# A change to a kernel

A Trainium2 kernel in raw Bass. Each change is traced through the code before it is run; then its result is given, and at the end why.

## The inputs

From the reference program:

~~~python
D_MODEL = 1024
BATCH = 1
SEQ = 256
DEPTH = 2
N_EVEN = (DEPTH + 1) // 2
N_ODD = DEPTH // 2
EPS = 1e-6
NEG = -1e30
FORCE_SCORE = 1e9
Q_BLOCK = 128
FOX_HEADS = 8
FOX_DH = 64
GDN_HEADS = 4
GDN_DH = 128
GDN_CONV = 4
GDN_CHUNK = 64
NSA_HEADS = 8
NSA_KV_HEADS = 2
NSA_GROUP = NSA_HEADS // NSA_KV_HEADS
NSA_DH = 64
CMP_LEN = 32
CMP_STRIDE = 16
CMP_HIDDEN = 256
SLC_LEN = 64
SLC_TOPK = 16
WINDOW = 512
GLA_HEADS = 4
GLA_DK = 64
GLA_DV = 128
GLA_GATE_RANK = 16
GLA_TAU = 16.0
GLA_CHUNK = 64
REL_BUCKETS = 32
REL_MAX_DIST = 128
N_EXPERTS = 64
TOP_K = 6
D_EXPERT = 256
D_SHARED = 256
N_GROUPS = 8
TOPK_GROUPS = 4
ROUTE_SCALE = 2.5
MOE_BLOCK = 128
FOX_W = FOX_HEADS * FOX_DH
GDN_W = GDN_HEADS * GDN_DH
NSA_W = NSA_HEADS * NSA_DH
NSA_KV_W = NSA_KV_HEADS * NSA_DH
GLA_KW = GLA_HEADS * GLA_DK
GLA_W = GLA_HEADS * GLA_DV
EV_SIZES = (FOX_W, FOX_W, FOX_W, FOX_HEADS, 3 * GDN_W, GDN_HEADS, GDN_HEADS, GDN_W)
EV_IN = sum(EV_SIZES)
OD_IN = sum(OD_SIZES)
F32 = jnp.float32
~~~

The reference program's inputs, by name, type and shape:

~~~text
x: float32 [1, 256, 1024]
c: float32 [1, 1024]
ada_w: float32 [2, 1024, 6144]
ada_b: float32 [2, 6144]
norm_mix: float32 [2, 1024]
norm_ffn: float32 [2, 1024]
rel_bias: float32 [32, 8]
ev_w_in: float32 [1, 1024, 3600]
ev_w_out: float32 [1, 1024, 1024]
fox_fb: float32 [1, 8]
fox_qn: float32 [1, 64]
fox_kn: float32 [1, 64]
gdn_conv: float32 [1, 4, 1536]
gdn_a_log: float32 [1, 4]
gdn_dt_bias: float32 [1, 4]
gdn_on: float32 [1, 128]
od_w_in: float32 [1, 1024, 2856]
od_w_out: float32 [1, 1024, 1024]
nsa_qn: float32 [1, 64]
nsa_kn: float32 [1, 64]
nsa_pos: float32 [1, 2, 32, 64]
nsa_cmp_w1: float32 [1, 2, 2048, 256]
nsa_cmp_w2: float32 [1, 2, 256, 64]
gla_wg_up: float32 [1, 16, 256]
gla_bg: float32 [1, 256]
gla_on: float32 [1, 128]
moe_router: float32 [2, 1024, 64]
moe_bias: float32 [2, 64]
moe_wg: float32 [2, 64, 1024, 256]
moe_wu: float32 [2, 64, 1024, 256]
moe_wd: float32 [2, 64, 256, 1024]
sh_wg: float32 [2, 1024, 256]
sh_wu: float32 [2, 1024, 256]
sh_wd: float32 [2, 256, 1024]
~~~

## The kernel

This version passes the check below. Parts that the changes do not touch are left out, as marked.

~~~python
import math
from contextlib import ExitStack
import numpy as np
import concourse.bass as bass
from concourse import mybir
F32 = mybir.dt.float32
F32R = mybir.dt.float32r
ALU = mybir.AluOpType
ACT = mybir.ActivationFunctionType
AX = mybir.AxisListType
P = 128
D = 1024
T = 256
NT = T // P
# ... lines 15 to 20 left out
FH, FDH = 8, 64
GH, GD = 4, 128
NH, NDH, NKV = 8, 64, 2
CMP_LEN, CMP_STRIDE = 32, 16
NCMP = (T - CMP_LEN) // CMP_STRIDE + 1
ROW = 2 * T
CHID = 256
LH, LDK, LDV, LRANK = 4, 64, 128, 16
TAU = 16.0
BUCKETS, MAXDIST = 32, 128
E, TOPK, GROUPS, TOPG = 64, 6, 8, 4
# ... lines 32 to 34 left out
SLOTS = 3
# ... lines 36 to 44 left out
EV_SMALL = FH + 2 * GH
OD_TOK = 2 * NKV * NDH + LH * LDV
OD_GATES = 3 * NH
EV_TILES = 24
OD_TILES = 18
# ... lines 50 to 64 left out
EPS1, EPS64, EPS128, ONE, ZERO = range(5)
SML, SMALLW = columns([
    ("sml", 2 * 16), ("logf", 16), ("gate", 8), ("z", 32), ("lg", 32), ("beta", 8), ("be", 8), ("gc", 8),
    ("ngc", 8), ("eg", 8), ("ea", 4), ("kdc", 16), ("mx", 12), ("nmx", 12), ("rs", 12), ("rg", 12),
    ("ngate", 48), ("chid", 120), ("kcn", 16), ("csq", 16), ("crms", 16),
    ("m8", 128), ("gs", 16), ("g8", 16), ("e8", 16), ("gm", 16), ("left", 4), ("wsum", 4)])
def constants():
# ... lines 72 to 77 left out
    put("ones", np.ones((P, P)))
    put("bd", (i // 64 == j // 64) * 1.0)
    put("tri", (same & (i <= j)) * 1.0)
    put("ntri", np.concatenate([(i <= j) * -1.0, -np.ones((P, P))], 1))
# ... lines 82 to 90 left out
    exact = BUCKETS // 2
    n = np.maximum(dist, 0)
    large = exact + (np.log(np.maximum(n, 1).astype(np.float32) / np.float32(exact))
                     / np.float32(math.log(MAXDIST / exact)) * np.float32(BUCKETS - exact)).astype(np.int32)
    bucket = np.where(n < exact, n, np.minimum(large, BUCKETS - 1))
    oh = np.zeros((BUCKETS + 1, 512), np.float32)
    oh[bucket, np.arange(512)] = 1.0
    oh[BUCKETS] = np.where(dist < 0, NEG, 0.0)
    put("ohr", oh)
    put("ohf", oh[:, ::-1])
    q = np.arange(T).reshape(NT, P).T
    end = np.arange(NCMP) * CMP_STRIDE + CMP_LEN - 1
    put("cmask", (end[None, None, :] <= q[:, :, None]).reshape(P, -1) * 1.0)
    put("eps", np.tile(np.array([[EPS, 64 * EPS, 128 * EPS, 1.0, 0.0, 0, 0, 0]]), (P, 1)))
# ... lines 105 to 112 stand in the diff
def width_of(name):
    if name == "in0.0":
        return KT * (FH * FDH + EV_SMALL)
# ... lines 116 to 122 left out
def program(nc, xT_in, par_in, cst_in, mix_in, moe_in, outT):
    with ExitStack() as ctx:
# ... lines 125 to 127 left out
        def S(name):
            if name not in sems:
                sems[name] = ctx.enter_context(nc.semaphore(name))
            return sems[name]
        bank = [ctx.enter_context(nc.psum_tensor(f"bank{i}", [P, 512], F32)) for i in range(8)]
# ... lines 133 to 138 left out
        yT = sb("yT", [P, KT, T])
# ... lines 140 to 142 left out
        rms = sb("rms", [P, T])
        relrow = sb("relrow", [NH, 512])
        relc = sb("relc", [P, NT, NCMP, NH])
# ... lines 146 to 150 left out
        feat = mb("feat", [P, EV_TILES, T])
# ... lines 152 to 160 left out
        def sl(name, shape):
            lo, hi = SML[name]
            letters = "abcd"[:len(shape)]
            dims = " ".join(letters)
            return small[:, lo:hi].rearrange(f"p ({dims}) -> p {dims}", **dict(zip(letters, shape)))
# ... lines 166 to 168 left out
        qpad = blocks(0, (FH, T))
# ... lines 170 to 172 left out
        conv = blocks(20, (12, T))
        frms = blocks(32, (8, T))
        squares = blocks(40, (8, T))
# ... lines 176 to 183 left out
        orms = blocks(40, (GH, T))
# ... lines 185 to 191 left out
        nrms = blocks(32, (6, T))
# ... lines 193 to 198 left out
        kcn = sl("kcn", (16,))[:, 0:NCMP]
        csq = sl("csq", (16,))[:, 0:NCMP]
# ... lines 201 to 217 left out
        rel_dram = nc.dram_tensor("rel_rows", [NH, P * (ROW + 1)], F32)
        def pr(name, a=0, b=None):
            lo, hi = PAR[name]
            return par[:, lo + a:(hi if b is None else lo + b)]
        def cs(name, a=0, b=None):
            lo, hi = CST[name]
            return cst[:, lo + a:(hi if b is None else lo + b)]
        def eps(k):
            return cs("eps", k, k + 1)
        ident, ones = cs("ident"), cs("ones")
# ... lines 228 to 230 left out
        for key in order:
            slot = n_load % SLOTS
            if key[0] == "experts":
                first = [landed[(n_load + e) % SLOTS] + 16 * (e // SLOTS + 1) for e in range(E)]
                place[key] = (n_load, first)
# ... lines 236 to 242 left out
        def piece_split(layer, x, c):
            value = 4 * x + 1 if x == 0 and c == 0 else 4 * x + (0, 2, 3, 5)[c]
# ... lines 245 to 251 stand in the diff
        @block.sync
        def _(sp):
# ... lines 254 to 257 left out
            def released(key, e=0):
# ... lines 259 to 266 left out
                if name.startswith("in0"):
                    return ("tok_ready", 1) if s == 0 else ("feat_ready", 6 * s)
                if name.startswith("in1"):
                    return [("tok_half", 1), ("tok_ready", 2)][s] if s < 2 else ("feat_ready", EV_TILES + 6 * (s - 1))
# ... lines 271 to 316 left out
            for key in order:
                if key == ("mix", "out0.0"):
                    sp.wait_ge(S("rel_copied"), 2)
                    dst = bass.AP(rel_dram, 0, [[P * (ROW + 1), NH], [ROW + 1, P], [1, ROW]])
                    sp.dma_start(dst, relrow[:, :].unsqueeze(1).to_broadcast([NH, P, ROW])
                                 ).then_inc(S("rel_stored"), 16)
                if key == ("mix", "in1.3"):
                    sp.wait_ge(S("rel_stored"), 16)
                    sp.wait_ge(S("x_added"), 2 * KT)
                    for t in range(NT):
                        src = bass.AP(rel_dram, 255 - P * t, [[ROW, P], [P * (ROW + 1), NH], [1, T]])
# ... lines 328 to 337 left out
        def _(pe):
            def mm(out, lhsT, rhs, start, stop):
                return pe.matmul(out, lhsT, rhs, start=start, stop=stop)
            def tr(out, in_):
                return pe.transpose(out, in_, ident)
            def full(key):
                n, value = place[key]
                pe.wait_ge(S(f"slot_full{n % SLOTS}"), value)
# ... lines 346 to 355 stand in the diff
                                  k == 0, k == KT - 1)
                last.then_inc(S("ada_used"), 1)
            def mod_columns(i):
                pe.wait_ge(S("mod_row"), 2 * (i + 1))
                for m in range(6):
                    last = pe.transpose(mod_banks(i)[1][:, 400 + m:401 + m], modrow[0:1, m * P:(m + 1) * P],
                                        ident[0:1, 0:1])
                last.then_inc(S("mod_turned"), 1)
            def feature_sum(n):
                pe.wait_ge(S("sq_ready"), n)
                for k in range(KT):
                    last = mm(bank[4][:, 0:T], ones, yT[:, k, :], k == 0, k == KT - 1)
# ... lines 368 to 373 left out
            def project_features(w, tiles, j0, first_tile):
                for m in range(tiles):
                    j = j0 + m
                    if j >= 3:
                        pe.wait_ge(S("feat_copied"), first_tile + j - 2)
# ... lines 379 to 381 left out
                    last.then_inc(S("feat_ready"), 1)
# ... lines 383 to 395 left out
            def head_sums(weights, sq, tiles, banks):
                for b in range(tiles // 2):
                    last = mm(bank[banks[b]][:, :], weights, sq[:, 2 * b:2 * b + 2, :], True, True)
                return last
# ... lines 400 to 418 left out
            def moe(layer):
                feature_sum(2 * layer + 2)
                pe.wait_ge(S("h_ready"), 2 * layer + 2)
                for t in range(NT):
                    for k in range(KT):
                        last = mm(bank[6][:, t * E:(t + 1) * E], hT[:, k, t * P:(t + 1) * P],
                                  pr("router")[:, (layer * KT + k) * E:(layer * KT + k + 1) * E],
# ... lines 426 to 445 left out
                    step(x)
                step(X - 1, last_expert=True)
# ... lines 448 to 457 stand in the diff
            project_tokens(w, 0, FH * FDH, [bank[0][:, :], bank[1][:, :]])
# ... lines 459 to 478 stand in the diff
            def fox_scores(u):
                h, qt = units[u]
# ... lines 481 to 484 left out
                mm(s[:, 0:keys], qpad[:, h, qt * P:(qt + 1) * P], feat[:, 4 + h // 2, 0:keys], True, False)
                mm(s[:, qt * P:(qt + 1) * P], ident, cs("maskq"), False, False)
                last = mm(s[:, 0:keys], logf[:, 0, h:h + 1].to_broadcast([P, P]), cs("ntri")[:, 0:keys],
                          False, qt == 0)
                if qt:
                    last = mm(s[:, P:2 * P], logf[:, 1, h:h + 1].to_broadcast([P, P]), cs("ntri")[:, 0:P],
                              False, True)
                last.then_inc(S("fox_s"), 1)
            def fox_turn(u):
                h, qt = units[u]
                pe.wait_ge(S("fox_p"), u + 1)
                if u >= 2:
                    pe.wait_ge(S("fox_pT"), u - 1)
# ... lines 498 to 500 left out
            def fox_values(u):
                h, qt = units[u]
                pe.wait_ge(S("fox_pT"), u + 1)
# ... lines 504 to 509 left out
            for u in range(len(units) + 2):
                if u < len(units):
                    fox_scores(u)
                if 1 <= u <= len(units):
# ... lines 514 to 525 stand in the diff
            pe.wait_ge(S("gdn_g"), 1)
            for t in range(NT):
                last = mm(bank[6][:, t * GH:(t + 1) * GH], cs("tri"), gate[:, t, :], True, True)
            last.then_inc(S("gdn_cum"), 1)
            pe.wait_ge(S("gdn_qk"), 4)
            pe.wait_ge(S("gdn_rms"), 4)
            pe.wait_ge(S("fox_o"), 4)
            for t in range(NT):
                for h in range(GH):
                    cols = slice(h * P, (h + 1) * P)
                    g = gate[:, t, h:h + 1].to_broadcast([P, P])
                    mm(bank[3 * t][:, cols], g, cs("tri"), True, True)
                    mm(bank[3 * t + 1][:, cols], g, cs("tri"), True, False)
                    mm(bank[3 * t + 1][:, cols], ident, cs("mpos"), False, True)
                    mm(bank[3 * t + 2][:, cols], g, cs("tri"), True, False)
                    last = mm(bank[3 * t + 2][:, cols], ident, cs("mneg"), False, True)
            last.then_inc(S("gdn_gb"), 1)
            pe.wait_ge(S("gdn_gc"), 2)
            for t in range(NT):
                for h in range(GH):
                    k = feat[:, 12 + h, t * P:(t + 1) * P]
# ... lines 547 to 549 left out
            for t in range(NT):
                for h in range(GH):
                    k = feat[:, 12 + h, t * P:(t + 1) * P]
                    mm(bank[t][:, h * P:(h + 1) * P], k, feat[:, 8 + h, t * P:(t + 1) * P], True, True)
                    tr(bank[2 + t][:, h * P:(h + 1) * P], k)
                    last = tr(bank[4 + t][:, h * P:(h + 1) * P], feat[:, 16 + h, t * P:(t + 1) * P])
# ... lines 556 to 586 left out
            pe.wait_ge(S("mod_copied"), 15)
# ... lines 588 to 593 left out
            for n in range(NCH):
# ... lines 595 to 610 left out
                for h in range(GH):
                    o = bank[3][:, h * CHUNK:(h + 1) * CHUNK]
                    if n:
                        mm(o, state[:, h, :], feat[:, 8 + h, t * P + c0:t * P + c0 + CHUNK], True, False)
# ... lines 615 to 617 left out
            for b in range(2):
                last = mm(bank[5 + b][:, :], ones, osq[:, 2 * b:2 * b + 2, :], True, True)
            last.then_inc(S("og_ss"), 1)
            pe.wait_ge(S("og_rms"), 2)
            mod_rows(15)
            mod_columns(15)
# ... lines 624 to 633 left out
                last = mm(bank[7][0:LRANK, 0:T], w[:, k, OD_GATES:OD_GATES + LRANK], hT[:, k, :],
                          k == 0, k == KT - 1)
            last.then_inc(S("tok_ready"), 1)
# ... lines 637 to 642 stand in the diff
                          pr("wg_up")[0:LRANK, :], True, True)
            last.then_inc(S("gla_z"), 1)
            pe.wait_ge(S("cmp_blk"), 8)
            for kv in range(2):
                w = full(("mix", f"cmp.{kv}"))
                for ht in range(2):
                    for l in range(16):
                        last = mm(bank[2 + kv][:, ht * 32:ht * 32 + 2 * NCMP],
# ... lines 651 to 653 left out
            for kv in range(2):
                w = full(("mix", f"cmp.{kv}"))
                pe.wait_ge(S("cmp_a"), kv + 1)
                if kv == 0:
                    for n, (ht, g) in enumerate([(a, b) for a in range(2) for b in range(2)]):
                        c = 16 * CHID + (ht * 2 + g) * P
                        last = mm(bank[2][:, 256:256 + NCMP], w[:, c:c + P],
                                  chid[:, kv, ht, g * NCMP:(g + 1) * NCMP], n == 0, n == 3)
                else:
                    for g in range(NKV):
                        for ht in range(2):
                            c = 16 * CHID + ht * NDH
                            last = mm(bank[3][0:NCMP, 256 + g * NDH:256 + (g + 1) * NDH],
# ... lines 667 to 676 stand in the diff
            pe.wait_ge(S("cmp_kv"), 3)
            pe.wait_ge(S("nsa_rms"), 4)
            pe.wait_ge(S("gla_zc"), 1)
            nunits = [(h0 + i, qt) for h0 in range(4) for qt in range(NT) for i in (0, 4)]
            def nsa_scores(u):
# ... lines 682 to 685 left out
                q = qpad[:, h, qt * P:(qt + 1) * P]
                for br in range(2):
                    mm(bank[u % 2][:, br * T:br * T + keys], q, feat[:, 4 + br, 0:keys], True, True)
                if u:
                    pe.wait_ge(S("nsa_b"), 2 * u)
                mm(bank[6][:, 0:NCMP], q, kcn[:, :], True, True).then_inc(S("nsa_s"), 1)
            def nsa_turn(u):
# ... lines 693 to 702 left out
                tr(bank[7][0:NCMP, 0:P], nprob[u % 2][:, 512:512 + NCMP]
                   ).then_inc(S("nsa_turned"), 1)
            def nsa_values(u):
# ... lines 706 to 711 left out
                mm(out, vcpad[0:NCMP, g, :], nprobT[u % 2][0:NCMP, 512:512 + P], g == 0, False)
# ... lines 713 to 728 left out
            for f in range(2):
                for t in range(NT):
                    last = mm(bank[0][:, (f * NT + t) * P:(f * NT + t + 1) * P], loga[:, t, f * P:(f + 1) * P],
                              cs("tri"), True, True)
# ... lines 733 to 763 left out
            for b in range(2):
                last = mm(bank[1 + b][:, :], ones, osq[:, 2 * b:2 * b + 2, :], True, True)
            last.then_inc(S("og_ss"), 1)
            out_projection(1)
# ... lines 768 to 774 stand in the diff
                if name is None:
                    count[0] += 1
                    ins.then_inc(S("act_chain"), 1)
                    sc.wait_ge(S("act_chain"), count[0])
                else:
# ... lines 780 to 799 stand in the diff
                    sc.wait_ge(S("mod_turned"), i)
                for half, b in enumerate(mod_banks(i)):
                    copy(modrow[0:1, half * SC // 2:(half + 1) * SC // 2], b[0:1, 0:SC // 2], "mod_row")
            def moe(layer):
# ... lines 804 to 806 left out
                def high(x, c, k, step=None):
# ... lines 808 to 815 left out
                    copy(piece[c][0][:, :], w, "hi_ready")
                def silu(x, ft):
                    sc.wait_ge(S("gu_ready"), x * 2 + (gu0 + ft + 1))
                    act(silu_g[:, ft, :], bank[4 + ft][:, 0:T], ACT.Silu, "silu_ready")
# ... lines 820 to 832 left out
                rms_root(2 * layer + 2)
# ... lines 834 to 837 left out
                copy(h2[0][:, :, :], hT[:, :, :], "h_high")
# ... lines 839 to 845 left out
                copy(wTs[:, :], bank[7][0:E, 0:T], "route_copied")
# ... lines 847 to 854 left out
                for x in range(TAIL, X):
                    step(x, x, has_next=x + 1 < X, has_after=x + 2 < X)
# ... lines 857 to 863 stand in the diff
            sc.wait_ge(S("tok_ready"), 1)
            for t in range(NT):
                v = bank[t][:, :].rearrange("p (h d) -> p h d", d=FDH)
# ... lines 867 to 884 stand in the diff
                    sc.wait_ge(S("fox_nmax"), u + 1)
                    if u >= 2:
                        sc.wait_ge(S("fox_turned"), u - 1)
                    act(prob[u % 2][:, 0:keys], bank[u % 2][:, 0:keys], ACT.Exp, "fox_exp",
                        bias=sl("nmx", (12,))[:, u % 2:u % 2 + 1], accum_out=sl("rs", (12,))[:, u % 2:u % 2 + 1])
                if u >= 1:
                    keys = P * ((u - 1) // 2 % 2 + 1)
                    sc.wait_ge(S("fox_turned"), u)
# ... lines 893 to 914 stand in the diff
            act(sl("eg", (8,)), gc, ACT.Exp, "gdn_eg")
            sc.wait_ge(S("gdn_gb"), 1)
            for t in range(NT):
                act(Eb[:, t, :, :].rearrange("p a b -> p (a b)"), bank[3 * t][:, :], ACT.Exp, "gdn_decay")
                for h in range(GH):
                    i, cols = t * GH + h, slice(h * P, (h + 1) * P)
                    act(Dm[:, t, h, :], bank[3 * t + 1][:, cols], ACT.Exp, "gdn_decay", scale=-1.0,
                        bias=gc[:, i:i + 1])
                    act(DT[:, t, h, :], bank[3 * t + 2][:, cols], ACT.Exp, "gdn_decay", bias=ngc[:, i:i + 1])
            sc.wait_ge(S("gdn_at"), 1)
            for t in range(NT):
                copy(AT[:, t, :, :].rearrange("p a b -> p (a b)"), bank[6 + t][:, :], "gdn_atc")
            for lv in range(1, len(LEVELS)):
# ... lines 928 to 930 left out
                for t in range(NT):
                    copy(Pm[:, t, :, :].rearrange("p a b -> p (a b)"), bank[t][:, :], "inv_pc")
                if lv <= 4:
                    mod_evac(10 + lv)
            sc.wait_ge(S("gdn_uw"), 1)
            for t in range(NT):
                copy(wT[:, t, :, :].rearrange("p a b -> p (a b)"), bank[t][:, :], "gdn_uwc")
            for n in range(NCH):
                sc.wait_ge(S("gdn_o"), n + 1)
# ... lines 940 to 948 stand in the diff
            sc.wait_ge(S("pads_zero"), 5)
            sc.wait_ge(S("tok_ready"), 2)
            for t in range(NT):
                v = bank[t][:, 0:2 * NKV * NDH].rearrange("p (b g d) -> p b g d", b=2, g=NKV)
                for g in range(NKV):
                    copy(nvpad[:, t, :, g, g * NDH:(g + 1) * NDH], v[:, :, g, :], "tok_copied")
                copy(toks[:, t, 0:256], bank[t][:, 256:512], "tok_copied")
                copy(toks[:, t, 256:512], bank[2 + t][:, 0:256], "tok_copied")
            copy(lgT[0:LRANK, :], bank[7][0:LRANK, 0:T], "tok_copied")
# ... lines 958 to 964 stand in the diff
                sc.wait_ge(S("cmp_h"), kv + 1)
                h = bank[2 + kv][:, 0:64].rearrange("p (a b) -> p a b", a=2)[:, :, 0:NKV * NCMP]
                act(chid[:, kv, :, :], h, ACT.Silu, "cmp_a")
            sc.wait_ge(S("cmp_o"), 1)
            copy(kcn, bank[2][:, 256:256 + NCMP], "cmp_kv")
            sc.wait_ge(S("cmp_o"), 2)
# ... lines 971 to 981 stand in the diff
                    keys, c = P * (u // 2 % 2 + 1), 3 * (u % 2)
                    nm, rs = sl("nmx", (12,)), sl("rs", (12,))
                    sc.wait_ge(S("nsa_nmax"), u + 1)
                    act(nprob[u % 2][:, 512:512 + NCMP], nprob[u % 2][:, 512:512 + NCMP], ACT.Exp, "nsa_exp",
                        bias=nm[:, c:c + 1], accum_out=rs[:, c:c + 1])
                    for br in range(2):
                        p = nprob[u % 2][:, br * T:br * T + keys]
                        act(p, p, ACT.Exp, "nsa_exp", bias=nm[:, c + br + 1:c + br + 2],
                            accum_out=rs[:, c + br + 1:c + br + 2])
                if u >= 1:
# ... lines 992 to 997 left out
                    copy(dst, src, "nsa_pT")
                    copy(nprobT[v % 2][0:NCMP, 512:512 + P], bank[7][0:NCMP, 0:P], "nsa_pT")
                if u >= 4 and u % 4 == 0 and u < units:
                    sc.wait_ge(S("nsa_pv"), u)
                    copy(yT[:, u // 4 - 1, :], bank[4 + (u // 4 - 1) % 2][:, 0:T], "nsa_o")
            sc.wait_ge(S("nsa_pv"), units)
            copy(yT[:, 3, :], bank[5][:, 0:T], "nsa_o")
            sc.wait_ge(S("gla_Gc"), 1)
            act(EG, G, ACT.Exp, "gla_exp")
            act(EnG, G, ACT.Exp, "gla_exp", scale=-1.0)
            sc.wait_ge(S("gla_dG"), 1)
            act(edG, edG, ACT.Exp, "gla_exp")
            for b in range(2):
                act(feat[:, 10 + 2 * b:12 + 2 * b, :], feat[:, 10 + 2 * b:12 + 2 * b, :], ACT.Silu, "gla_silu")
            for n in range(NCH):
                sc.wait_ge(S("gla_o"), n + 1)
# ... lines 1014 to 1022 stand in the diff
            count = [0]
            def chain(ins):
                count[0] += 1
                ins.then_inc(S("vec_chain"), 1)
                ve.wait_ge(S("vec_chain"), count[0])
            def sig(ins, name):
                ins.then_inc(S(name), 1)
            def mod_add(i):
                ve.wait_ge(S("mod_turned"), i + 1)
                sig(ve.tensor_tensor(mod[:, 6 * i:6 * i + 6], mod_banks(i)[1][:, 400:406],
                                     pr("ada_b")[:, 6 * i:6 * i + 6], ALU.add), "mod_copied")
            def norm(n):
                layer, half = (n - 1) // 2, (n - 1) % 2
                for b in range(4):
                    x2 = xT[:, 2 * b:2 * b + 2, :]
                    last = ve.tensor_tensor(yT[:, 2 * b:2 * b + 2, :], x2, x2, ALU.mult)
                    if b < 3:
# ... lines 1040 to 1048 stand in the diff
                ve.wait_ge(S("rms_root"), n)
                for k in range(KT):
                    chain(ve.scalar_tensor_tensor(hT[:, k, :], xT[:, k, :], gain[:, k:k + 1], rms[:, :],
# ... lines 1052 to 1066 left out
            def pick(v, thr, k, n, out, buf):
                eq, gt, run = buf[0][:, :, 0:n], buf[1][:, :, 0:n], [buf[2][:, :, 0:n], buf[3][:, :, 0:n]]
                left = sl("left", (NT, 2))[:, :, 0:1]
# ... lines 1070 to 1072 left out
                chain(ve.tensor_scalar(left, left, -1.0, float(k), ALU.mult, ALU.add))
# ... lines 1074 to 1083 left out
            def routing(layer):
                ve.wait_ge(S("score_ready"), layer + 1)
                bias = pr("e_bias")[:, layer * E:(layer + 1) * E]
# ... lines 1087 to 1179 left out
            def square(out, in_, name):
                sig(ve.tensor_tensor(out, in_, in_, ALU.mult), name)
            def output_norm(layer, on, silu_first):
                for b in range(2):
                    square(osq[:, 2 * b:2 * b + 2, :], og[:, 2 * b:2 * b + 2, :], "og_sq")
                ve.wait_ge(S("og_rms"), 2 * (layer + 1))
                for b in range(2):
                    r = orms[:, 2 * b:2 * b + 2, :]
                    o = og[:, 2 * b:2 * b + 2, :]
                    chain(ve.scalar_tensor_tensor(o, o, on, r, ALU.mult, ALU.mult))
                    sig(ve.tensor_tensor(yT[:, 4 + 2 * b:6 + 2 * b, :], o,
                                         feat[:, silu_first + 2 * b:silu_first + 2 * b + 2, :], ALU.mult), "y_ready")
# ... lines 1192 to 1194 left out
            z, lg = sl("z", (NT, EV_SMALL)), sl("lg", (NT, EV_SMALL))
            ve.wait_ge(S("tok_copied"), 6)
            sig(ve.tensor_tensor(z[:, :, 0:FH], sml[:, :, 0:FH],
                                 pr("fox_fb").unsqueeze(1).to_broadcast([P, NT, FH]), ALU.add), "z_ready")
            sig(ve.tensor_tensor(z[:, :, FH:FH + GH], sml[:, :, FH:FH + GH],
                                 pr("dt_bias").unsqueeze(1).to_broadcast([P, NT, GH]), ALU.add), "z_ready")
            sig(ve.tensor_copy(z[:, :, FH + GH:EV_SMALL], sml[:, :, FH + GH:EV_SMALL]), "z_ready")
            for b in range(4):
# ... lines 1203 to 1209 stand in the diff
                    src, dst = feat[:, 8 + j, 0:T - tap], conv[:, j, tap:T]
                    if tap == 0:
                        chain(ve.tensor_scalar(dst, src, w, None, ALU.mult))
                    elif tap < 3:
# ... lines 1214 to 1219 stand in the diff
            sig(ve.tensor_tensor(logf, logf, lg[:, :, 0:FH], ALU.subtract), "logf_ready")
            chain(ve.tensor_scalar(gate, z[:, :, FH:FH + GH], 0.0, None, ALU.max))
            chain(ve.tensor_tensor(gate, gate, lg[:, :, FH:FH + GH], ALU.add))
# ... lines 1223 to 1235 stand in the diff
                    keys, c = P * (u // 2 % 2 + 1), u % 2
                    ve.wait_ge(S("fox_s"), u + 1)
                    chain(ve.reduce_max(mx[:, c:c + 1], bank[c][:, 0:keys], AX.X))
# ... lines 1239 to 1241 left out
                if u >= 1:
                    keys, c = P * ((u - 1) // 2 % 2 + 1), (u - 1) % 2
                    ve.wait_ge(S("fox_exp"), u)
# ... lines 1245 to 1262 stand in the diff
            sig(ve.tensor_copy(gc, bank[6][:, 0:8]), "gdn_gc")
            sig(ve.tensor_scalar(ngc, bank[6][:, 0:8], -1.0, None, ALU.mult), "gdn_gc")
            ve.wait_ge(S("gdn_eg"), 1)
            ve.wait_ge(S("beta_ready"), 1)
            chain(ve.tensor_tensor(be, beta, sl("eg", (8,)), ALU.mult))
# ... lines 1268 to 1274 left out
            kdc = sl("kdc", (2, 8))
# ... lines 1276 to 1279 left out
            ve.wait_ge(S("fox_pv"), 4 * FH // 2)
# ... lines 1281 to 1284 left out
            for t in range(NT):
# ... lines 1286 to 1291 left out
                q = feat[:, 8:12, t * P:(t + 1) * P]
                sig(ve.tensor_tensor(q, q, Eb[:, t, :, :], ALU.mult), "gdn_qd")
            ve.wait_ge(S("gdn_qk"), 4)
# ... lines 1295 to 1338 left out
            ve.wait_ge(S("gdn_silu"), 8)
            output_norm(0, pr("gdn_on"), 20)
            mod_add(15)
# ... lines 1342 to 1344 left out
            ve.wait_ge(S("feat_copied"), EV_TILES + 6)
            for b in range(3):
                f = feat[:, 2 * b:2 * b + 2, :]
                square(yT[:, 2 * b:2 * b + 2, :], f, "nsa_sq")
            ve.wait_ge(S("feat_copied"), EV_TILES + OD_TILES)
            for kv in range(2):
                for g in range(NKV):
                    for s in range(2):
                        rows = slice(64 * s, 64 * s + 64)
                        src = feat[rows, 14 + 2 * kv + g, 16 * s:16 * s + 16 * NCMP].rearrange(
                            "p (n l) -> p l n", l=16)
                        pos = pr("pos")[rows, 16 * kv:16 * kv + 16].unsqueeze(2).to_broadcast([64, 16, NCMP])
                        sig(ve.tensor_tensor(blk[rows, kv, :, g * NCMP:(g + 1) * NCMP], src, pos, ALU.add),
                            "cmp_blk")
            ve.wait_ge(S("gla_z"), 1)
            sig(ve.tensor_tensor(lz, bank[0][:, :].rearrange("p (a b) -> p a b", a=NT),
                                 pr("bg").unsqueeze(1).to_broadcast([P, NT, 256]), ALU.add), "gla_zc")
            ve.wait_ge(S("gla_lg"), 1)
# ... lines 1363 to 1378 stand in the diff
            units = [(h0 + i, qt) for h0 in range(4) for qt in range(NT) for i in (0, 4)]
            ngate = sl("ngate", (NT, OD_GATES))
            for u in range(len(units) + 1):
                if u < len(units):
                    h, qt = units[u]
                    keys, c = P * (qt + 1), 3 * (u % 2)
                    p = nprob[u % 2][:, 0:512].rearrange("p (b k) -> p b k", b=2)[:, :, 0:keys]
                    pc = nprob[u % 2][:, 512:512 + NCMP]
# ... lines 1387 to 1392 left out
                    sig(ve.tensor_tensor(pc, bank[6][:, 0:NCMP], relc[:, qt, :, h],
# ... lines 1394 to 1398 left out
                if u >= 1:
                    h, qt = units[u - 1]
                    keys, c = P * (qt + 1), 3 * ((u - 1) % 2)
                    rg = sl("rg", (12,))[:, c:c + 3]
# ... lines 1403 to 1405 left out
                    pc = nprob[(u - 1) % 2][:, 512:512 + NCMP]
                    sig(ve.scalar_tensor_tensor(pc, pc, rg[:, 0:1], cs("cmask")[:, qt * NCMP:(qt + 1) * NCMP],
# ... lines 1408 to 1422 left out
            ve.wait_ge(S("pads_zero"), 6)
            for odd in range(2):
                rows = slice(64 * odd, 64 * odd + 64)
# ... lines 1426 to 1453 left out
        def _(gp):
            gp.memset(qpad, 0.0).then_inc(S("pads_zero"), 1)
            gp.memset(vpad, 0.0).then_inc(S("pads_zero"), 1)
            gp.wait_ge(S("gdn_atc"), 2)
            gp.wait_ge(S("params_landed"), 32)
            gp.wait_ge(S("gdn_ss"), 1)
# ... lines 1460 to 1466 left out
            gp.memset(qpad, 0.0).then_inc(S("pads_zero"), 1)
            gp.memset(nvpad, 0.0).then_inc(S("pads_zero"), 1)
            gp.memset(vcpad, 0.0).then_inc(S("pads_zero"), 1)
            gp.wait_ge(S("nsa_nmax"), 2 * NH)
            gp.memset(lqd, 0.0).then_inc(S("pads_zero"), 1)
def tiles(a, width=P):
    r, c = a.shape
    return a.reshape(r // width, width, c).transpose(1, 0, 2).reshape(width, -1)
def lay_out(i):
# ... lines 1476 to 1505 left out
    pair = np.concatenate([np.r_[64 * h:64 * h + 64, 64 * (h + 4):64 * (h + 4) + 64] for h in range(4)])
# ... lines 1507 to 1510 left out
    nq, kc, vc, ks, vs, kw, vw, ng, lq, lk, lv, lg, lr = (od[:, a:b] for a, b in zip(od_cut, od_cut[1:]))
# ... lines 1512 to 1520 left out
    for n, name in enumerate(NAMES):
# ... lines 1522 to 1532 left out
        else:
            first = w1[s].reshape(2, 16, NDH, CHID).transpose(0, 2, 1, 3).reshape(P, 16 * CHID)
# ... lines 1535 to 1568 left out
~~~

## The check

Each version is built for the chip and then run in the instruction-level simulator with its race detector on. The run must end, and the outputs must be finite and agree with the reference within bounds. A version can fail by a data race, a semaphore race, a deadlock, NaN or inf, wrong values, a read of memory that it has not written, or a refusal by the build. The simulator fills memory that was never written with NaN and refuses most reads of bytes that still belong to an earlier tile. The race detector takes semaphore waits and drains, with what follows from them, as order. Queue order serves between TensorE's matmuls and transposes, except in the row-tile case below; on another engine it does not order a compute instruction's write after an earlier compute instruction's read, whatever the distance. It also counts as data races, when nothing orders them, two engines on one PSUM bank and 32-partition quadrant, reads included; two matmuls from different row tiles of one tiling mode into one bank and quadrant; and two Pool instructions in which different Q7 cores both read or both write the same 16 partitions, the cores being counted from each operand's start partition. A wait on an engine's compute instruction covers its earlier compute instructions. Most reads of SBUF or PSUM bytes last written under another tensor's name are refused, padding included.

## Change 1, to the kernel above

~~~diff
--- before.py
+++ after.py
@@ -105,8 +105,8 @@
     put("half", np.stack([(np.arange(P) < 64), (np.arange(P) >= 64)], 1) * 1.0)
     return c
 def mixer_loads():
-    names = [f"ada0.{s}" for s in range(4)] + [f"in0.{s}" for s in range(5)]
-    names += [f"ada0.{s}" for s in range(4, 8)] + [f"ada1.{s}" for s in range(8)] + ["out0.0", "out0.1"]
+    names = [f"ada0.{s}" for s in range(3)] + [f"in0.{s}" for s in range(5)]
+    names += [f"ada0.{s}" for s in range(3, 8)] + [f"ada1.{s}" for s in range(8)] + ["out0.0", "out0.1"]
     names += [f"in1.{s}" for s in range(5)] + ["cmp.0", "cmp.1", "out1.0", "out1.1"]
     return names
 NAMES = mixer_loads()
@@ -245,7 +245,7 @@
             return 4 * X * layer + (4 * X if (x, c) == (X - 1, 3) else value)
         ADAS = [(0, s) for s in range(8)] + [(1, s) for s in range(8)]
         def mod_banks(i):
-            return (bank[2], bank[3]) if i < 4 and i % 2 else (bank[6], bank[7])
+            return (bank[2], bank[3]) if i == 1 else (bank[6], bank[7])
         def slot_of(key):
             return ring[place[key][0] % SLOTS]
         block = ctx.enter_context(nc.Block())
@@ -346,10 +346,8 @@
                 return slot_of(key)
             def mod_rows(i):
                 w = full(("mix", "ada%d.%d" % ADAS[i]))[:, :].rearrange("p (k n) -> p k n", k=KT)
-                if i >= 4:
-                    pe.wait_ge(S("mod_copied"), i)
-                elif i >= 2:
-                    pe.wait_ge(S("mod_copied"), i - 1)
+                if i >= 2:
+                    pe.wait_ge(S("mod_copied"), i if i > 2 else 1)
                 for half, b in enumerate(mod_banks(i)):
                     for k in range(KT):
                         last = mm(b[0:1, 0:SC // 2], cond[:, k:k + 1], w[:, k, half * SC // 2:(half + 1) * SC // 2],
@@ -448,10 +446,10 @@
             pe.wait_ge(S("params_landed"), 32)
             pe.wait_ge(S("cond_ready"), 1)
             mod_rows(0)
-            for i in range(1, 4):
+            for i in range(1, 3):
                 mod_rows(i)
                 mod_columns(i - 1)
-            mod_columns(3)
+            mod_columns(2)
             feature_sum(1)
             pe.wait_ge(S("h_ready"), 1)
             w = full(("mix", "in0.0"))[:, 0:KT * (FH * FDH + EV_SMALL)].rearrange("p (k n) -> p k n", k=KT)
@@ -459,20 +457,27 @@
             project_tokens(w, FH * FDH, FH * FDH + EV_SMALL, [bank[2][:, 0:16], bank[3][:, 0:16]]
                            ).then_inc(S("tok_ready"), 1)
             for s in range(4):
+                if s == 2:
+                    pe.wait_ge(S("tok_copied"), 6)
+                    pe.wait_ge(S("fox_sq"), 4)
+                    head_sums(cs("bd"), yT, 8, [0, 1, 2, 3]).then_inc(S("fox_ss"), 1)
+                if s == 3:
+                    pe.wait_ge(S("fox_rms"), 4)
+                    pe.wait_ge(S("gdn_sq"), 4)
+                    head_sums(ones, squares, 8, [0, 1, 2, 3]).then_inc(S("gdn_ss"), 1)
                 w = full(("mix", f"in0.{s + 1}"))[:, :].rearrange("p (k n) -> p k n", k=KT)
                 project_features(w, 6, 6 * s, 0)
-            pe.wait_ge(S("tok_copied"), 6)
+            pe.wait_ge(S("feat_copied"), EV_TILES)
             rel = pr("rel")[0:BUCKETS + 1, :]
-            mm(bank[0][0:NH, :], rel, cs("ohr")[0:BUCKETS + 1, :], True, True)
+            mm(bank[4][0:NH, :], rel, cs("ohr")[0:BUCKETS + 1, :], True, True)
             for t in range(NT):
                 for n in range(NCMP):
                     d0 = 256 + P * t - CMP_STRIDE * n - CMP_LEN + 1
-                    last = mm(bank[1][:, (t * NCMP + n) * NH:(t * NCMP + n + 1) * NH],
+                    last = mm(bank[5][:, (t * NCMP + n) * NH:(t * NCMP + n + 1) * NH],
                               cs("ohf")[0:BUCKETS + 1, d0:d0 + P], rel, True, True)
             last.then_inc(S("rel_ready"), 1)
             pe.wait_ge(S("rel_copied"), 2)
-            pe.wait_ge(S("fox_sq"), 4)
-            head_sums(cs("bd"), yT, 8, [0, 1, 2, 3]).then_inc(S("fox_ss"), 1)
+            pe.wait_ge(S("gdn_rms"), 4)
             pe.wait_ge(S("fox_qk"), 3)
             pe.wait_ge(S("logf_ready"), 1)
             units = [(h0 + i, qt) for h0 in range(0, FH, 2) for qt in range(NT) for i in range(2)]
@@ -514,12 +519,8 @@
                     fox_turn(u - 1)
                 if u >= 2:
                     fox_values(u - 2)
-                if 1 <= u < 12:
-                    (mod_rows if u % 2 else mod_columns)(4 + (u - 1) // 2)
-            pe.wait_ge(S("gdn_sq"), 4)
-            pe.wait_ge(S("fox_pT"), len(units))
-            head_sums(ones, squares, 8, [0, 1, 2, 3]).then_inc(S("gdn_ss"), 1)
-            mod_columns(9)
+                if 1 <= u < 14:
+                    (mod_rows if u % 2 else mod_columns)(3 + (u - 1) // 2)
             mod_rows(10)
             mod_columns(10)
             pe.wait_ge(S("mod_copied"), 11)
@@ -637,6 +638,11 @@
             for s in range(3):
                 w = full(("mix", f"in1.{s + 2}"))[:, :].rearrange("p (k n) -> p k n", k=KT)
                 project_features(w, 6, 6 * s, EV_TILES)
+            pe.wait_ge(S("nsa_sq"), 3)
+            pe.wait_ge(S("feat_copied"), EV_TILES + OD_TILES)
+            for b in range(3):
+                last = mm(bank[4 + b][:, :], cs("bd"), yT[:, 2 * b:2 * b + 2, :], True, True)
+            last.then_inc(S("nsa_ss"), 1)
             pe.wait_ge(S("tok_copied"), 17)
             for t in range(NT):
                 last = mm(bank[0][:, t * 256:(t + 1) * 256], lgT[0:LRANK, t * P:(t + 1) * P],
@@ -667,10 +673,6 @@
                                       chid[:, kv, ht, g * NCMP:(g + 1) * NCMP], w[:, c:c + NDH],
                                       ht == 0, ht == 1)
                 last.then_inc(S("cmp_o"), 1)
-            pe.wait_ge(S("nsa_sq"), 3)
-            pe.wait_ge(S("feat_copied"), EV_TILES + OD_TILES)
-            for b in range(3):
-                mm(bank[4 + b][:, :], cs("bd"), yT[:, 2 * b:2 * b + 2, :], True, True)
             pe.wait_ge(S("cmp_sq"), 1)
             mm(bank[7][:, 0:NCMP], cs("bd"), csq[:, :], True, True).then_inc(S("nsa_ss"), 1)
             pe.wait_ge(S("nsa_qk"), 4)
@@ -768,7 +770,7 @@
             moe(1)
         @block.scalar
         def _(sc):
-            count = [0]
+            count = [0, 0]
             def act(out, in_, func, name=None, **kw):
                 kw.setdefault("bias", eps(ZERO)[0:out.shape[0], :])
                 ins = sc.activation(out, in_, func, **kw)
@@ -780,20 +782,26 @@
                     ins.then_inc(S(name), 1)
             def copy(out, in_, name):
                 sc.activation(out, in_, ACT.Copy).then_inc(S(name), 1)
-            def inverse_root(out, sums, name, scale, shift):
-                act(out, sums, ACT.Ln, scale=scale, bias=eps(shift))
-                act(out, out, ACT.Exp, name, scale=-0.5)
+            def inverse_roots(sums, name):
+                for out, total, scale, shift in sums:
+                    act(out, total, ACT.Ln, "root_log", scale=scale, bias=eps(shift))
+                    count[1] += 1
+                sc.wait_ge(S("root_log"), count[1])
+                for out, _, _, _ in sums:
+                    act(out, out, ACT.Exp, name, scale=-0.5)
+            def pair(buffer, b):
+                return buffer[:, 2 * b:2 * b + 2, :].rearrange("p a b -> p (a b)")
             def rms_root(n):
                 sc.wait_ge(S("ss_ready"), n)
-                inverse_root(rms[:, :], bank[4][:, 0:T], "rms_root", 1.0 / D, EPS1)
+                inverse_roots([(rms[:, :], bank[4][:, 0:T], 1.0 / D, EPS1)], "rms_root")
             def log_part(x, out, name):
                 act(out, x, ACT.Abs)
                 act(out, out, ACT.Exp, scale=-1.0)
                 act(out, out, ACT.Ln, name, bias=eps(ONE))
-            def copy_features(first, tiles):
-                for j in range(first, first + tiles):
-                    sc.wait_ge(S("feat_ready"), j + 1)
-                    copy(feat[:, j - first, :], bank[4 + (j - first) % 3][:, 0:T], "feat_copied")
+            def copy_features(first, a, b):
+                for j in range(a, b):
+                    sc.wait_ge(S("feat_ready"), first + j + 1)
+                    copy(feat[:, j, :], bank[4 + j % 3][:, 0:T], "feat_copied")
             def mod_evac(i):
                 sc.wait_ge(S("ada_used"), i + 1)
                 if i:
@@ -857,7 +865,7 @@
             sc.wait_ge(S("params_landed"), 32)
             act(cond[:, :], pr("c"), ACT.Silu, "cond_ready")
             act(sl("ea", (GH,)), pr("a_log"), ACT.Exp, "ea_ready")
-            for i in range(4):
+            for i in range(3):
                 mod_evac(i)
             rms_root(1)
             sc.wait_ge(S("pads_zero"), 2)
@@ -867,18 +875,32 @@
                 for odd in range(2):
                     copy(vpad[:, t, odd::2, odd * FDH:(odd + 1) * FDH], v[:, odd::2, :], "tok_copied")
                 copy(sml[:, t, :], bank[2 + t][:, 0:EV_SMALL], "tok_copied")
-            copy_features(0, EV_TILES)
+            copy_features(0, 0, 12)
+            sc.wait_ge(S("fox_ss"), 1)
+            inverse_roots([(pair(frms, b), bank[b][:, :], 1.0 if b < 2 else 1.0 / FDH, EPS64 if b < 2 else EPS1)
+                           for b in range(4)], "fox_rms")
+            copy_features(0, 12, 15)
             z, lg = sl("z", (NT, EV_SMALL)), sl("lg", (NT, EV_SMALL))
             sc.wait_ge(S("z_ready"), 3)
+            log_part(z[:, :, 0:FH + GH], lg[:, :, 0:FH + GH], "lg_ready")
+            copy_features(0, 15, 18)
+            for b in range(4):
+                sc.wait_ge(S("conv_ready"), 2 * b + 2)
+                act(feat[:, 8 + 2 * b:10 + 2 * b, :], conv[:, 2 * b:2 * b + 2, :], ACT.Silu, "gdn_silu")
+            sc.wait_ge(S("gdn_ss"), 1)
+            inverse_roots([(pair(squares, b), bank[b][:, :], float(GD) if b < 2 else 1.0,
+                            EPS128 if b < 2 else EPS1) for b in range(4)], "gdn_rms")
+            copy_features(0, 18, EV_TILES)
+            for b in range(4, 6):
+                sc.wait_ge(S("conv_ready"), 2 * b + 2)
+                act(feat[:, 8 + 2 * b:10 + 2 * b, :], conv[:, 2 * b:2 * b + 2, :], ACT.Silu, "gdn_silu")
+            sc.wait_ge(S("feat_copied"), EV_TILES)
+            for b in range(2):
+                act(feat[:, 20 + 2 * b:22 + 2 * b, :], feat[:, 20 + 2 * b:22 + 2 * b, :], ACT.Silu, "gdn_silu")
             act(sl("beta", (NT, GH)), z[:, :, FH + GH:EV_SMALL], ACT.Sigmoid, "beta_ready")
-            log_part(z[:, :, 0:FH + GH], lg[:, :, 0:FH + GH], "lg_ready")
             sc.wait_ge(S("rel_ready"), 1)
-            copy(relrow[:, :], bank[0][0:NH, :], "rel_copied")
-            copy(relc[:, :, :, :].rearrange("p a b c -> p (a b c)"), bank[1][:, 0:NT * NCMP * NH], "rel_copied")
-            for b in range(4):
-                sc.wait_ge(S("fox_ss"), 1)
-                inverse_root(frms[:, 2 * b:2 * b + 2, :].rearrange("p a b -> p (a b)"),
-                             bank[b][:, :], "fox_rms", 1.0 if b < 2 else 1.0 / FDH, EPS64 if b < 2 else EPS1)
+            copy(relrow[:, :], bank[4][0:NH, :], "rel_copied")
+            copy(relc[:, :, :, :].rearrange("p a b c -> p (a b c)"), bank[5][:, 0:NT * NCMP * NH], "rel_copied")
             for u in range(4 * FH // 2 + 1):
                 if u < 4 * FH // 2:
                     keys = P * (u // 2 % 2 + 1)
@@ -893,22 +915,13 @@
                     if u >= 3:
                         sc.wait_ge(S("fox_pv"), u - 2)
                     copy(probT[(u - 1) % 2][:, 0:keys], bank[2 + (u - 1) % 2][:, 0:keys], "fox_pT")
-                if 1 <= u < 12 and u % 2:
-                    mod_evac(4 + (u - 1) // 2)
+                if 1 <= u < 14 and u % 2:
+                    mod_evac(3 + (u - 1) // 2)
                 if u >= 4 and u % 4 == 0 and u < 4 * FH // 2:
                     sc.wait_ge(S("fox_pv"), u)
                     copy(yT[:, u // 4 - 1, :], bank[4 + (u // 4 - 1) % 2][:, 0:T], "fox_o")
             sc.wait_ge(S("fox_pv"), 4 * FH // 2)
             copy(yT[:, FH // 2 - 1, :], bank[4 + (FH // 2 - 1) % 2][:, 0:T], "fox_o")
-            sc.wait_ge(S("conv_ready"), 12)
-            for b in range(6):
-                act(feat[:, 8 + 2 * b:10 + 2 * b, :], conv[:, 2 * b:2 * b + 2, :], ACT.Silu, "gdn_silu")
-            for b in range(2):
-                act(feat[:, 20 + 2 * b:22 + 2 * b, :], feat[:, 20 + 2 * b:22 + 2 * b, :], ACT.Silu, "gdn_silu")
-            sc.wait_ge(S("gdn_ss"), 1)
-            for b in range(4):
-                inverse_root(frms[:, 2 * b:2 * b + 2, :].rearrange("p a b -> p (a b)"),
-                             bank[b][:, :], "gdn_rms", float(GD) if b < 2 else 1.0, EPS128 if b < 2 else EPS1)
             mod_evac(10)
             sc.wait_ge(S("gdn_gc"), 2)
             gc, ngc = sl("gc", (8,)), sl("ngc", (8,))
@@ -940,9 +953,7 @@
                 copy(og[:, :, n * CHUNK:(n + 1) * CHUNK], bank[3][:, 0:GH * CHUNK].rearrange(
                     "p (h c) -> p h c", h=GH), "gdn_oc")
             sc.wait_ge(S("og_ss"), 1)
-            for b in range(2):
-                inverse_root(orms[:, 2 * b:2 * b + 2, :].rearrange("p a b -> p (a b)"),
-                             bank[5 + b][:, :], "og_rms", 1.0 / GD, EPS1)
+            inverse_roots([(pair(orms, b), bank[5 + b][:, :], 1.0 / GD, EPS1) for b in range(2)], "og_rms")
             mod_evac(15)
             moe(0)
             rms_root(3)
@@ -958,7 +969,10 @@
             for t in range(NT):
                 act(sl("ngate", (NT, OD_GATES))[:, t, :], bank[2 + t][:, 256:256 + OD_GATES], ACT.Sigmoid,
                     "tok_copied")
-            copy_features(EV_TILES, OD_TILES)
+            copy_features(EV_TILES, 0, OD_TILES)
+            sc.wait_ge(S("nsa_ss"), 1)
+            inverse_roots([(pair(nrms, b), bank[4 + b][:, :], 1.0 if b < 2 else 1.0 / NDH,
+                            EPS64 if b < 2 else EPS1) for b in range(3)], "nsa_rms")
             sc.wait_ge(S("gla_zc"), 1)
             log_part(lz, loga, "gla_lg")
             for kv in range(2):
@@ -971,11 +985,8 @@
             for g in range(NKV):
                 copy(vcpad[0:NCMP, g, g * NDH:(g + 1) * NDH], bank[3][0:NCMP, 256 + g * NDH:256 + (g + 1) * NDH],
                      "cmp_kv")
-            sc.wait_ge(S("nsa_ss"), 1)
-            for b in range(3):
-                inverse_root(nrms[:, 2 * b:2 * b + 2, :].rearrange("p a b -> p (a b)"),
-                             bank[4 + b][:, :], "nsa_rms", 1.0 if b < 2 else 1.0 / NDH, EPS64 if b < 2 else EPS1)
-            inverse_root(sl("crms", (16,))[:, 0:NCMP], bank[7][:, 0:NCMP], "nsa_rms", 1.0 / NDH, EPS1)
+            sc.wait_ge(S("nsa_ss"), 2)
+            inverse_roots([(sl("crms", (16,))[:, 0:NCMP], bank[7][:, 0:NCMP], 1.0 / NDH, EPS1)], "nsa_rms")
             units = 2 * NH
             for u in range(units + 1):
                 if u < units:
@@ -1014,9 +1025,7 @@
                 copy(og[:, :, n * CHUNK:(n + 1) * CHUNK], bank[6][:, 0:LH * CHUNK].rearrange(
                     "p (h c) -> p h c", h=LH), "gla_oc")
             sc.wait_ge(S("og_ss"), 2)
-            for b in range(2):
-                inverse_root(orms[:, 2 * b:2 * b + 2, :].rearrange("p a b -> p (a b)"),
-                             bank[1 + b][:, :], "og_rms", 1.0 / LDV, EPS1)
+            inverse_roots([(pair(orms, b), bank[1 + b][:, :], 1.0 / LDV, EPS1) for b in range(2)], "og_rms")
             moe(1)
         @block.vector
         def _(ve):
@@ -1040,9 +1049,9 @@
                         chain(last)
                 sig(last, "sq_ready")
                 if n == 1:
-                    for i in range(4):
+                    for i in range(3):
                         mod_add(i)
-                ve.wait_ge(S("mod_copied"), 4 if n == 1 else 16)
+                ve.wait_ge(S("mod_copied"), 3 if n == 1 else 16)
                 m0 = 48 * layer + 24 * half
                 g0 = pr("norm_ffn" if half else "norm_mix")[:, layer * KT:(layer + 1) * KT]
                 chain(ve.scalar_tensor_tensor(gain[:, :], mod[:, m0 + KT:m0 + 2 * KT], 1.0, g0, ALU.add, ALU.mult))
@@ -1203,7 +1212,7 @@
                 ve.wait_ge(S("feat_copied"), 2 * b + 2)
                 f = feat[:, 2 * b:2 * b + 2, :]
                 square(yT[:, 2 * b:2 * b + 2, :], f, "fox_sq")
-            for j in range(12):
+            def convolve(j):
                 ve.wait_ge(S("feat_copied"), 8 + j + 1)
                 for tap in range(4):
                     w = pr("conv")[:, 4 * j + 3 - tap:4 * j + 4 - tap]
@@ -1214,6 +1223,21 @@
                         chain(ve.scalar_tensor_tensor(dst, src, w, dst, ALU.mult, ALU.add))
                     else:
                         sig(ve.scalar_tensor_tensor(dst, src, w, dst, ALU.mult, ALU.add), "conv_ready")
+            for j in range(7):
+                convolve(j)
+            ve.wait_ge(S("pads_zero"), 2)
+            ve.wait_ge(S("fox_rms"), 4)
+            for odd in range(2):
+                rows = slice(64 * odd, 64 * odd + 64)
+                sig(ve.scalar_tensor_tensor(qpad[rows, odd::2, :], feat[rows, 0:4, :], pr("fox_qn")[rows, :],
+                                            frms[rows, 0:4, :], ALU.mult, ALU.mult), "fox_qk")
+            sig(ve.scalar_tensor_tensor(feat[:, 4:8, :], feat[:, 4:8, :], pr("fox_kn"), frms[:, 4:8, :],
+                                        ALU.mult, ALU.mult), "fox_qk")
+            convolve(7)
+            for b in range(4):
+                ve.wait_ge(S("gdn_silu"), b + 1)
+                f = feat[:, 8 + 2 * b:10 + 2 * b, :]
+                square(squares[:, 2 * b:2 * b + 2, :], f, "gdn_sq")
             ve.wait_ge(S("lg_ready"), 1)
             ve.wait_ge(S("ea_ready"), 1)
             chain(ve.tensor_scalar(logf, z[:, :, 0:FH], 0.0, None, ALU.min))
@@ -1223,13 +1247,12 @@
             chain(ve.tensor_scalar(gate, gate, -1.0, None, ALU.mult))
             sig(ve.tensor_tensor(gate, gate, sl("ea", (GH,)).unsqueeze(1).to_broadcast([P, NT, GH]), ALU.mult),
                 "gdn_g")
-            ve.wait_ge(S("fox_rms"), 4)
-            for odd in range(2):
-                rows = slice(64 * odd, 64 * odd + 64)
-                sig(ve.scalar_tensor_tensor(qpad[rows, odd::2, :], feat[rows, 0:4, :], pr("fox_qn")[rows, :],
-                                            frms[rows, 0:4, :], ALU.mult, ALU.mult), "fox_qk")
-            sig(ve.scalar_tensor_tensor(feat[:, 4:8, :], feat[:, 4:8, :], pr("fox_kn"), frms[:, 4:8, :],
-                                        ALU.mult, ALU.mult), "fox_qk")
+            for j in range(8, 12):
+                convolve(j)
+            for b in range(4):
+                ve.wait_ge(S("gdn_rms"), b + 1)
+                f = feat[:, 8 + 2 * b:10 + 2 * b, :]
+                sig(ve.tensor_tensor(f, f, squares[:, 2 * b:2 * b + 2, :], ALU.mult), "gdn_qk")
             mx, nmx, rs = sl("mx", (12,)), sl("nmx", (12,)), sl("rs", (12,))
             for u in range(4 * FH // 2 + 1):
                 if u < 4 * FH // 2:
@@ -1245,18 +1268,8 @@
                     chain(ve.reciprocal(rs[:, 4 + c:5 + c], rs[:, c:c + 1]))
                     p = prob[c][:, 0:keys]
                     sig(ve.tensor_scalar(p, p, rs[:, 4 + c:5 + c], None, ALU.mult), "fox_p")
-                if 2 <= u < 12 and u % 2 == 0:
-                    mod_add(4 + (u - 2) // 2)
-            for b in range(4):
-                ve.wait_ge(S("gdn_silu"), b + 1)
-                f = feat[:, 8 + 2 * b:10 + 2 * b, :]
-                square(squares[:, 2 * b:2 * b + 2, :], f, "gdn_sq")
-            for b in range(4):
-                ve.wait_ge(S("gdn_rms"), b + 1)
-                r, f = frms[:, 2 * b:2 * b + 2, :], feat[:, 8 + 2 * b:10 + 2 * b, :]
-                sig(ve.tensor_tensor(f, f, r, ALU.mult), "gdn_qk")
-                if b == 0:
-                    mod_add(9)
+                if 2 <= u < 14 and u % 2 == 0:
+                    mod_add(3 + (u - 2) // 2)
             mod_add(10)
             gc, ngc, be, beta = sl("gc", (8,)), sl("ngc", (8,)), sl("be", (8,)), sl("beta", (8,))
             ve.wait_ge(S("gdn_cum"), 1)
@@ -1363,16 +1376,18 @@
             chain(ve.tensor_scalar(lz, lz, 0.0, None, ALU.min))
             chain(ve.tensor_tensor(loga, lz, loga, ALU.subtract))
             sig(ve.tensor_scalar(loga, loga, 1.0 / TAU, None, ALU.mult), "gla_loga")
-            ve.wait_ge(S("cmp_kv"), 1)
-            square(csq, kcn, "cmp_sq")
-            ve.wait_ge(S("nsa_rms"), 4)
-            crms = sl("crms", (16,))[:, 0:NCMP]
+            ve.wait_ge(S("pads_zero"), 5)
+            ve.wait_ge(S("nsa_rms"), 3)
             for odd in range(2):
                 rows = slice(64 * odd, 64 * odd + 64)
                 sig(ve.scalar_tensor_tensor(qpad[rows, 4 * odd:4 * odd + 4, :], feat[rows, 0:4, :],
                                             pr("nsa_qn")[rows, :], nrms[rows, 0:4, :], ALU.mult, ALU.mult), "nsa_qk")
             sig(ve.scalar_tensor_tensor(feat[:, 4:6, :], feat[:, 4:6, :], pr("nsa_kn"), nrms[:, 4:6, :],
                                         ALU.mult, ALU.mult), "nsa_qk")
+            ve.wait_ge(S("cmp_kv"), 1)
+            square(csq, kcn, "cmp_sq")
+            ve.wait_ge(S("nsa_rms"), 4)
+            crms = sl("crms", (16,))[:, 0:NCMP]
             sig(ve.scalar_tensor_tensor(kcn, kcn, pr("nsa_kn"), crms, ALU.mult, ALU.mult), "nsa_qk")
             ve.wait_ge(S("nsa_qk"), 4)
             ve.wait_ge(S("brel_landed"), 32)
~~~

### Trace

1. The hunks in order.
 - `mixer_loads`: three ada pieces now precede the in0 pieces, with `ada0.3` to `ada0.7` after them.
 - `mod_banks`: banks 2 and 3 only for i == 1, otherwise 6 and 7.
 - `mod_rows`: wait on `mod_copied` of 1 for i = 2, and of i beyond that.
 - PE prologue: rows and columns 0 to 2.
 - PE in0: `fox_ss` sums before tile group 2 and `gdn_ss` sums before group 3, in banks 0 to 3. The rel products move to banks 4 and 5.
 - PE fox loop: the mod schedule becomes `1 <= u < 14` with base 3. The late gdn sums and `mod_columns(9)` go.
 - PE layer 1: the nsa sums move earlier, with their own `nsa_ss`.
 - ACT: `inverse_roots` with semaphore `root_log`, `pair`, and `copy_features(first, a, b)`. Roots and Silus move, gdn roots are written into `squares`, and `mod_evac` gets the new range.
 - ACT layer 1: nsa roots split over `nsa_ss` 1 and 2, and og roots batched.
 - DVE: `norm` does three `mod_add`s and waits for 3. `convolve` is split, and qk scaling and squares move earlier. The mod schedule becomes `2 <= u < 14` with base 3, and `mod_add(9)` goes.
 - DVE layer 1: qpad and feat scaling precede `csq`.

2. Prologue. PE runs rows 0, rows 1, columns 0, rows 2, columns 1, columns 2. Does rows 2 overwrite banks still in use? Rows 2 writes banks 6 and 7, which item 0 used. It waits for `mod_copied` 1, from `mod_add(0)`, which reads bank 7 after `mod_turned` 1. That turn followed `mod_row` 2, ACT's two evacuations. Rows 1 uses banks 2 and 3, which are untouched so far. `project_tokens` writes banks 2 and 3 after `h_ready` 1, and DVE reaches that only after `ve.wait_ge(S("mod_copied"), 3 if n == 1 else 16)`. Three increments exist by then, so the prologue runs.

3. The load ring. In0 releases go by `tok_ready` and `feat_ready`, the latter as `6 * s`, and PE still consumes in0.0 to in0.4 in order, then ada0.3. The load order matches PE's use. The ada release line is left out, so nothing is claimed about its form.

4. In0 interlock, first part. PE makes tiles 0 to 11, then waits for `tok_copied` 6 and `fox_sq` 4. DVE's four fox squares need `feat_copied` 8, and ACT's `copy_features(0, 0, 12)` gives 12. ACT then waits for `fox_ss` 1, which PE can now post. PE's tile 14 needs `feat_copied` 12 (present) and tile 15 needs 13. ACT supplies that after its fox roots, with `copy_features(0, 12, 15)`. `z_ready` 3 comes from DVE before the squares, so nothing circular appears.

5. In0 interlock, second part. DVE runs `convolve(0)` to `convolve(6)`, the last needing `feat_copied` 15, which is there. It scales q and k after `fox_rms` 4, then `convolve(7)` needs 16. ACT, after `log_part`, copies tiles 15 to 17, giving 18. ACT then wants `conv_ready` 2, 4, 6, 8, and the eighth comes from `convolve(7)`. Four `gdn_silu` feed four `gdn_sq`, PE posts `gdn_ss`, and ACT makes `gdn_rms`. PE then makes tiles 18 to 23 while ACT copies them. DVE's `convolve(11)` needs `feat_copied` 20, and ACT's last two pairs need `conv_ready` 10 and 12. All are met.

6. Is the in-place root in `squares` safe? PE's read of `squares` finishes before `gdn_ss`, and ACT's Ln waits for that. Exp follows `sc.wait_ge(S("root_log"), count[1])`, whose count is cumulative: 1 after `rms_root(1)`, 5 after fox, 9 after gdn. DVE multiplies only after `gdn_rms` b + 1. The new DVE write to qpad is preceded by `ve.wait_ge(S("pads_zero"), 2)`. Whether the `prob` buffers share blocks with `squares` is in left-out lines.

7. Banks for rel and fox. PE waits for `feat_copied` 24 before writing banks 4 and 5, so ACT's reads of them are over. It waits for `rel_copied` 2 and `gdn_rms` 4 before fox scores touch banks 0 and 1. Both readers are covered.

8. The mod schedule inside the fox loop. PE's line is `(mod_rows if u % 2 else mod_columns)(3 + (u - 1) // 2)` for u = 1 to 13.
 - u = 1: rows 3, which waits for `mod_copied` 3 (met).
 - u = 2: columns 3.
 - u = 3: rows 4, which waits for 4.
 - u = 7: rows 6.
 - u = 11: rows 8.
 - u = 12: columns 3 + 11 // 2 = 8.
 - u = 13: rows 3 + 12 // 2 = 9.
 - u = 14 would be columns 9, but `1 <= u < 14` excludes it.

9. Is columns 9 issued elsewhere? The old code ended at u = 11 with rows 9 and followed with an explicit `mod_columns(9)`, and the diff removes that call. After the loop come `mod_rows(10)` and `mod_columns(10)`. No printed line calls item 9's columns.

10. The DVE side: `if 2 <= u < 14 and u % 2 == 0: mod_add(3 + (u - 2) // 2)`. u = 2 gives 3, u = 8 gives 6, and u = 12 gives 8. The old `mod_add(9)` inside the gdn_rms loop is removed as well, and the next call is `mod_add(10)`. `mod_copied` thus counts items 0 to 8, which is 9. Could a hidden line raise it? In the passing code the printed calls are 0 to 3, 4 to 8, 9, 10 and 15. With 11 to 14 in left-out lines they make exactly the 16 that `norm` waits for, so no spare increment exists.

11. Following to the stop. ACT at u = 13 does `mod_evac(9)`: `ada_used` 10 comes from rows 9 and `mod_turned` 9 from columns 8, so `mod_row` reaches 20. The fox loop goes on to u = 33. PE then enters `mod_rows(10)` and meets `pe.wait_ge(S("mod_copied"), i if i > 2 else 1)` with i = 10. The value is 9. DVE sits in `mod_add(10)` on `mod_turned` 11 while that stands at 9. ACT sits in `mod_evac(10)` on `ada_used` 11, at 10. Each of the three waits for a later act of another, so none moves.

12. The remaining places in brief. The layer-1 nsa sums use banks 4 to 6 after `feat_copied` 42 and `nsa_sq` 3, and `nsa_ss` 1 then 2 match the two ACT waits. These lie beyond the stop.

13. Weighing. The missing turn and add of item 9 stop the kernel on every schedule, late in layer 0's mixer. The earlier parts traced show ordered accesses, and the one unresolved point is block aliasing in left-out lines, which is only possible. The forecast is a deadlock, PE waiting for `mod_copied` 10 with 9 reached.

Verdict before the run: it deadlocks (chance of passing: 3 in 100).

### Result

The version deadlocked.

~~~text
DeadlockException: Deadlock detected!
simulate(): machine quiescent with 43 timeline(s) still parked — deadlock:
  core 0 I-1061: parked on SemWait { wait: SyncWait { sync_type: semaphore, id: 125, ant_name: Some("mod_copied"), wait_mode: sem_ge_imm, wait_value: Some(10), wait_reg: None }, receive_overhead_ns: 29 }
  core 0 I-3580: parked on SemWait { wait: SyncWait { sync_type: semaphore, id: 105, ant_name: Some("ada_used"), wait_mode: sem_ge_imm, wait_value: Some(11), wait_reg: None }, receive_overhead_ns: 4 }
  core 0 I-4608: parked on SemWait { wait: SyncWait { sync_type: semaphore, id: 124, ant_name: Some("mod_turned"), wait_mode: sem_ge_imm, wait_value: Some(11), wait_reg: None }, receive_overhead_ns: 7 }
[cut]
~~~

## Trying a fix

Steps 9 to 11 found this: item 9 lost its column turn and its add. The message agrees: PE parks on `mod_copied` 10, ACT on `ada_used` 11, DVE on `mod_turned` 11; the rest is cut. The repair must supply both calls, inside the loops at u = 14.

~~~diff
--- before.py
+++ after.py
@@ -520,5 +520,5 @@
                 if u >= 2:
                     fox_values(u - 2)
-                if 1 <= u < 14:
+                if 1 <= u < 15:
                     (mod_rows if u % 2 else mod_columns)(3 + (u - 1) // 2)
             mod_rows(10)
@@ -1269,5 +1269,5 @@
                     p = prob[c][:, 0:keys]
                     sig(ve.tensor_scalar(p, p, rs[:, 4 + c:5 + c], None, ALU.mult), "fox_p")
-                if 2 <= u < 14 and u % 2 == 0:
+                if 2 <= u < 15 and u % 2 == 0:
                     mod_add(3 + (u - 2) // 2)
             mod_add(10)
~~~

At u = 14 PE turns item 9 after `mod_row` 20, which ACT posts at u = 13, and DVE adds item 9 after `fox_p` 14, so `mod_copied` reaches 10. ACT needs no change: its last evacuation is already item 9. The remaining risk is a fault hidden behind the stop, such as `nrms`, now written earlier, sharing blocks with live layer-1 tensors in left-out lines. That is possible but less likely than a pass. Chance of passing: 82 in 100.

The patched version passed the check.

The run confirms that items 0 to 9, with both calls at u = 14, let the kernel finish with correct values; the patched version was not run on a chip. The patch cures the fault and gives up nothing of the change. Neither hunk was run alone. "its last evacuation is already item 9" holds only inside the fox loop: `mod_evac(10)` follows. The feared sharing of `nrms` caused no failure. The place u = 14 is a choice and not a need: by the code both calls could also stand after the loops, before item 10, as they did before the change (not run).

## Why change 1 failed

The deciding rule comes from the code: a wait for ten needs ten increments where each adds 1. Before the change, the explicit `mod_columns(9)` and `mod_add(9)` after the loops supplied the tenth. The turn alone would not restore it, since only the add raises `mod_copied`. The same instructions would hang a chip; the Trainium skill's page "Debugging Trainium Hangs" lists an unsatisfiable set of semaphore waits as a cause (not run).

The trace in hindsight. The forecast of a deadlock was right, and steps 8 to 11 decided it.

Step 11 is false in "The fox loop goes on to u = 33". `units` has 4 × 2 × 2 = 16 entries, so PE's `range(len(units) + 2)` ends at u = 17, and the ACT and DVE loops end at u = 16. The deadlock does not depend on that number.

Step 3 left the ada release line open and step 6 left the sharing of `prob` with `squares` open. Both rested on left-out lines, so step 13 is false in "the one unresolved point": there were two. The patched version keeps that load order and those buffers and passes, so the check finds no fault in either. Step 10 placed items 11 to 14 in left-out lines by counting to 16.

To carry over. When the first item, the range or the tail calls of a pipelined schedule change, compute the last item that each engine's loop reaches, with rows, turn, evacuation and add counted separately, and compare the totals with the waits that follow.
